# A change to a kernel

A Trainium2 kernel in Tile. Each change is traced through the code before it is run; then its result is given, and at the end why.

## The inputs

From the reference program:

~~~python
D_MODEL = 1024
BATCH = 1
SEQ = 256
DEPTH = 1
GRID_W = 64
CTX_LEN = 256
D_MIX = D_MODEL
NA_WIDTH = D_MIX // 2
NA_HEADS = 8
NA_HEAD_DIM = NA_WIDTH // NA_HEADS
NA_KH_MAX = 8
NA_KW = 16
SGU_WIDTH = D_MIX - NA_WIDTH
SGU_GROUPS = 4
SGU_GROUP_DIM = SGU_WIDTH // SGU_GROUPS
CHUNK = 128
N_EXPERTS = 32
TOP_K = 4
D_FF_EXPERT = D_MODEL
SWIGLU_LIMIT = 7.0
SWIGLU_ALPHA = 1.702
LN_EPS = 1e-5
DEEPNORM_ALPHA = (2.0 * DEPTH) ** 0.25
DEEPNORM_BETA = (8.0 * DEPTH) ** -0.25
Q_OFF = 0
K_OFF = NA_WIDTH
V_OFF = 2 * NA_WIDTH
U_OFF = 3 * NA_WIDTH
D_IN = U_OFF + 2 * SGU_WIDTH
kernel_name = "hybrid_natten_sgu_moe_dit_block"
_first_inputs = setup_inputs
_narrow_inputs = setup_inputs
~~~

## The kernel

This version passes the check below. Parts that the changes do not touch are left out, as marked.

~~~python
from contextlib import ExitStack
import concourse.bass as bass
import concourse.tile as tile
from concourse import mybir
from concourse.bass import ds
from concourse.masks import make_identity
from concourse._compat import with_exitstack
F32 = mybir.dt.float32
F32R = mybir.dt.float32r
BF16 = mybir.dt.bfloat16
I32 = mybir.dt.int32
U32 = mybir.dt.uint32
# ... lines 13 to 15 left out
P = 128
D = 1024
KT = D // P
NTOK = 256
TT = NTOK // P
H = 8
NE = 32
FF = 1024
EPS = 1e-5
# ... lines 25 to 32 stand in the diff
    tc: tile.TileContext,
    x, c, cx, c_ctx, ada_w, ada_b, w_in, rpb, sgu_ln_g, sgu_ln_b, sgu_w, sgu_b,
    w_out, ln1_g, ln1_b, ln2_g, ln2_b, router_w, router_b,
    exp_w_gu, exp_b_gu, exp_w_down, exp_b_down,
    out,
):
    nc = tc.nc
    V, S, G, PE, SP = nc.vector, nc.scalar, nc.gpsimd, nc.tensor, nc.sync
    x, cx, out = x[0], cx[0], out[0]
    ada_w, ada_b, w_in, rpb = ada_w[0], ada_b[0], w_in[0], rpb[0]
    sgu_w, sgu_b, w_out = sgu_w[0], sgu_b[0], w_out[0]
    router_w = router_w[0]
    w_gu, b_gu, w_dn, b_dn = exp_w_gu[0], exp_b_gu[0], exp_w_down[0], exp_b_down[0]
    cst = ctx.enter_context(tc.tile_pool(name="cst", bufs=1))
    uni = ctx.enter_context(tc.tile_pool(name="uni", bufs=1))
    mid2 = ctx.enter_context(tc.tile_pool(name="mid2", bufs=NB2))
    mo = ctx.enter_context(tc.tile_pool(name="mo", bufs=2))
    sm = ctx.enter_context(tc.tile_pool(name="sm", bufs=4))
# ... lines 51 to 54 left out
    def nm(s):
        uid[0] += 1
        return f"{s}_{uid[0]}"
    def mm_bank():
        return pm.tile([P, 512], F32, tag="mm", name=nm("mm"))
    def ax_bank():
        return pa.tile([P, 512], F32, tag="ax", name=nm("ax"))
    free_slots = list(range(NU))
    slot_of = {}
    def unit(name, dt=F32):
        i = free_slots.pop(0)
        t = uni.tile([P, 2048], dt, tag=f"u{i}", name=nm(name))
        slot_of[id(t)] = (i, t)
        return t
    def release(t):
        free_slots.append(slot_of.pop(id(t))[0])
    def t2(name, shape=None):
        t = mid2.tile([P, 512], F32, tag="t2", name=nm(name))
        return t if shape is None else t.rearrange("p (a n) -> p a n", a=shape)
    stream = []
    loaded = {}
    def pump(n=1, keep=0):
        while n > 0 and stream and len(free_slots) > keep:
            key, fn = stream.pop(0)
            t = unit("w")
            loaded[key] = (t, fn(t))
            n -= 1
    def weights(key):
        assert key in loaded or free_slots, (key, "no free unit")
        while key not in loaded:
            pump(1)
        return loaded[key][1]
    def done(key, refill=True):
        release(loaded.pop(key)[0])
        if refill:
            pump(1, keep=reserve[0])
    reserve = [0]
    def row_bc(src, n, parts=P):
        return bass.AP(tensor=src.tensor, offset=src.offset, ap=[[0, parts], [1, n]])
    ident = cst.tile([P, P], F32, name="ident")
# ... lines 95 to 137 stand in the diff
            v = t.rearrange("p (k n) -> p k n", n=n)
            SP.dma_start(v, src[:, col:col + n].rearrange("(k p) n -> p k n", p=P))
            return v
        return fn
# ... lines 142 to 194 left out
        G.tensor_tensor(r, r, mhalf, op=ALU.pow)
        return r
    def ln_stats(src, n):
        st = sm.tile([P, n // 512, 6], F32, tag=f"st{n}", name=nm("st"))
        for i in range(n // 512):
            V.bn_stats(st[:, i, :], src[:, i * 512:(i + 1) * 512])
        mv = sm.tile([P, 2], F32, tag="mv", name=nm("mv"))
        V.bn_aggr(mv, st)
        return mv[:, 0:1], rsqrt(mv[:, 1:2])
    lnx_u = unit("lnx")
# ... lines 205 to 214 stand in the diff
            V.scalar_tensor_tensor(nb, mu, -1.0, rs, op0=ALU.mult, op1=ALU.mult)
            S.activation(dst, src, AF.Identity, scale=rs, bias=nb)
        else:
            V.tensor_scalar(dst, src, mu, rs, op0=ALU.subtract, op1=ALU.mult)
    def ln_src(t):
        return xin[:, t, :] if t < 2 else cin[:, t - 2, :]
    st4 = {}
    def ln_head(t):
        st4[t] = ln_stats(ln_src(t), D)
    def ln_tail(t):
        src = ln_src(t)
        dst = lnx[:, t, :] if t < 2 else src
        normalise_rows(dst, src, *st4[t], t % 2)
        for hh in range(2):
            pt = ax_bank()
# ... lines 230 to 257 stand in the diff
            for r2 in range(2):
                PE.matmul(b[64 * r2:64 * r2 + 64, 0:384], flip,
# ... lines 260 to 274 stand in the diff
    G.memset(tri, 1.0)
    G.affine_select(out=tri, in_=tri, compare_op=ALU.is_gt, fill=0.0, base=0, pattern=[[1, P]],
# ... lines 277 to 297 stand in the diff
        bank = ax_bank()
        for j in range(4):
            row = (2 if j > 1 else 0) + q // 2
            off = (q % 2) * 256 + (j % 2) * P
            PE.matmul(bank[32 * j:32 * j + 32, 0:P], bsel[:, row, :], adab[:, off:off + P],
                      start=True, stop=False)
        for k in range(KT):
            for j in range(4):
                w = weights(("ada", j // 2, q))
                PE.matmul(bank[32 * j:32 * j + 32, 0:P], sT[:, k, :], w[:, k, (j % 2) * P:(j % 2 + 1) * P],
# ... lines 308 to 347 stand in the diff
        _, _, wh, wl = wsp
        for p, (st, mv) in enumerate(((hi, wh), (lo, wh), (hi, wl))):
# ... lines 350 to 369 stand in the diff
    for q in range(4):
        wsp = wsp_n
        if q == 2:
# ... lines 373 to 378 stand in the diff
            if q < 3 and kk == 0:
                pend = ada_quarter(q + 1)
        if q < 3:
            mod_quarter(q + 1, *pend)
        for kk in range(2):
# ... lines 384 to 394 stand in the diff
        S.copy(kT[:, ct, :], bank_k[ct])
    for i in range(2):
        V.tensor_scalar_mul(qT[:, 2 * i:2 * i + 2, :], bank_q[i].rearrange("p (a n) -> p a n", a=2), 0.125)
# ... lines 398 to 412 stand in the diff
    def ada_sum(k):
        w = weights(("adaB", k))
        V.scalar_tensor_tensor(accB_u, w[:, 0, :], sT[:, k, 0:1], accB_u, op0=ALU.mult, op1=ALU.add)
        done(("adaB", k))
    ada_bank = {}
    def ada_step(name, row, i):
        if i == 0:
            ada_bank[name] = ax_bank()
            for j in range(4):
                PE.matmul(ada_bank[name][32 * j:32 * j + 32, 0:256], bsel[:, row + j // 2, :],
                          adab[:, (j % 2) * 256:(j % 2) * 256 + 256], start=True, stop=False)
        w = weights((name, i))
        for kk in range(2):
            for j in range(4):
                PE.matmul(ada_bank[name][32 * j:32 * j + 32, 0:256], sT[:, 2 * i + kk, :],
# ... lines 428 to 435 stand in the diff
        wsp = wsp_n
        wsp_n = split(("ug", q + 1) if q < 3 else ("v", 0))
        for ct in range(4):
            for kk in range(2):
                prod_T(bank_u[ct // 2], (ct % 2) * 256, 256, wsp, kk, ct * P, 2 * q + kk,
                       q == 0 and kk == 0 and ct % 2 == 0, q == 3 and kk == 1 and ct % 2 == 1)
        for t in range(TT):
            for kk in range(2):
# ... lines 444 to 447 left out
    for t in range(TT):
        S.activation(gg[:, t, :], bank_g[t], AF.Gelu_apprx_tanh)
    prs, PTs = [], []
    def scores(p):
        qt, hp = p // 4, p % 4
        m0 = 2 if qt == 0 else 0
        st = sm.tile([P, 16], F32, tag="att", bufs=4, name=nm("att"))
        pr = []
        for a in range(2):
# ... lines 457 to 463 stand in the diff
            V.tensor_reduce(out=st[:, 2 + a:3 + a], in_=b[:, 256:512], axis=AX.X, op=ALU.max, negate=True)
            pr.append((t, b))
        V.tensor_tensor(st[:, 4:6], st[:, 0:2], st[:, 2:4], op=ALU.min)
        for a in range(2):
            t, b = pr[a]
            S.activation(t[:, 256:512], b[:, 256:512], AF.Exp, bias=st[:, 4 + a:5 + a], accum_out=st[:, 6 + a:7 + a])
            S.activation(t[:, 0:256], t[:, 0:256], AF.Exp, bias=st[:, 4 + a:5 + a], scale=-1.0,
                         accum_out=st[:, 8 + a:9 + a])
        prs.append(([t for t, _ in pr], st))
    def normalise(p):
        pr, st = prs[p]
# ... lines 475 to 478 left out
    def probsT(p):
        PT = []
        for t in prs[p][0]:
# ... lines 482 to 486 left out
            PT.append(o)
        PTs.append(PT)
    def att_out(p):
        qt, hp = p // 4, p % 4
        b = ax_bank()
        for kb in range(4):
            for j in range(2):
# ... lines 494 to 501 stand in the diff
        if q == 0:
            wsp_n = split(("v", 1))
            for t in range(TT):
                mu, rs = ln_stats(gg[:, t, :], 512)
                V.scalar_tensor_tensor(gg[:, t, :], gg[:, t, :], mu, slg, op0=ALU.subtract, op1=ALU.mult)
                V.scalar_tensor_tensor(gg[:, t, :], gg[:, t, :], rs, slb, op0=ALU.mult, op1=ALU.add)
        for t in range(4):
            for kk in range(4):
                prod_tok(bank_v[t], t, wsp, kk, 0, 4 * q + kk, q == 0 and kk == 0, q == 1 and kk == 3)
# ... lines 511 to 525 stand in the diff
            PE.matmul(b[:, g * P:(g + 1) * P], gg[:, t, g * P:(g + 1) * P], wsT[:, g, :],
                      start=g == 0, stop=g == 3)
        dst = catT[:, 4:8, t * P:(t + 1) * P]
        V.tensor_tensor(dst, b.rearrange("p (g n) -> p g n", g=4), sgb, op=ALU.add)
        V.tensor_tensor(dst, dst, uT[:, :, t * P:(t + 1) * P], op=ALU.mult)
    sh2 = cst.tile([P, KT], F32, name="sh2")
    sc2 = cst.tile([P, KT], F32, name="sc2")
# ... lines 533 to 542 left out
    def finish_S():
        rows = t2("rows")
# ... lines 545 to 550 left out
    def out_proj(t, n):
# ... lines 552 to 555 left out
        sl = slice(n * 512, (n + 1) * 512)
        tmp = t2("tmp")
# ... lines 558 to 560 left out
    def ln_chain(t):
        z = xin[:, t, :]
        mu, rs = ln_stats(z, D)
        V.scalar_tensor_tensor(z, z, mu, l1[:, 0, :], op0=ALU.subtract, op1=ALU.mult)
        V.scalar_tensor_tensor(z, z, rs, l1[:, 1, :], op0=ALU.mult, op1=ALU.add)
        mu, rs = ln_stats(z, D)
        normalise_rows(tM[:, t, 0:512], z[:, 0:512], mu, rs, 0)
        normalise_rows(tM[:, t, 512:D], z[:, 512:D], mu, rs, 1)
# ... lines 569 to 575 stand in the diff
        5: [lambda: ada_step("adaS", 8, 2)],
        6: [lambda: ada_step("adaS", 8, 3), finish_S],
# ... lines 578 to 585 stand in the diff
        if 0 < i <= NPR:
            normalise(i - 1)
        for f in fillers.get(i, []):
            f()
        if LOOK <= i < NPR + LOOK:
# ... lines 591 to 613 stand in the diff
            ada_step("adaG", 10, i)
        rows = t2("rows")
        S.copy(rows[:, 0:256], ada_bank["adaG"][:, 0:256])
# ... lines 617 to 623 stand in the diff
            kk = hh * 4 + k
            src = bank[:, k * P:(k + 1) * P]
            if k % 2:
                S.activation(dst[:, kk, :], src, AF.Identity, scale=sc2[:, kk:kk + 1], bias=sh2[:, kk:kk + 1])
            else:
                V.tensor_scalar(dst[:, kk, :], src, sc2[:, kk:kk + 1], sh2[:, kk:kk + 1],
                                op0=ALU.mult, op1=ALU.add)
    tT_u = [xg_u[:, 0:1024], xg_u[:, 1024:2048]]
    m8 = cst.tile([P, TT, 8], F32, name="m8")
    i8 = cst.tile([P, TT, 8], U32, name="i8")
# ... lines 634 to 641 stand in the diff
        V.max(m8[:, t, :], lg[:, t, :])
        V.max_index(i8[:, t, :], m8[:, t, :], lg[:, t, :])
        V.tensor_copy(idf[:, t, :], i8[:, t, 0:4])
        V.tensor_tensor(eq[:, t], iota0[:, None, 0:NE].to_broadcast([P, 4, NE]),
                        idf[:, t, :, None].to_broadcast([P, 4, NE]), op=ALU.is_equal)
        V.reduce_sum(msk[:, t, :], eq[:, t].rearrange("p j e -> p e j"), axis=AX.X)
        V.tensor_copy(mskb[:, t, :], msk[:, t, :])
    def gate(t):
        V.tensor_tensor(gt[:, t, :], m8[:, t, 0:4], m8[:, t, 0:1].to_broadcast([P, 4]), op=ALU.subtract)
        S.activation(gt[:, t, :], gt[:, t, :], AF.Exp, accum_out=gs_[:, t:t + 1])
        V.reciprocal(gs_[:, t:t + 1], gs_[:, t:t + 1])
# ... lines 653 to 659 stand in the diff
            pt = ax_bank()
            for k in range(4):
                PE.transpose(pt[:, k * P:(k + 1) * P], tM[:, t, (hh * 4 + k) * P:(hh * 4 + k + 1) * P], ident)
            modulate_cols(tT, pt, hh)
        b = mm_bank()
        for k in range(KT):
            PE.matmul(b[:, 0:NE], tT[:, k, :], rw[:, k, :], start=k == 0, stop=k == KT - 1)
# ... lines 667 to 679 left out
    for u in (l1_u, gg_u, cat_u):
        release(u)
    pump(NU)
    b = ax_bank()
    PE.matmul(b[:, 0:NE], tri, mskb[:, 0, :], start=True, stop=True)
    PE.matmul(b[:, NE:2 * NE], tri, mskb[:, 1, :], start=True, stop=False)
    PE.matmul(b[:, NE:2 * NE], ones_b, mskb[:, 0, :], start=False, stop=True)
# ... lines 687 to 694 stand in the diff
            V.tensor_tensor(oh[:, t], it[:, None, :].to_broadcast(shp[:1] + shp[2:]),
# ... lines 696 to 710 stand in the diff
        xg_i[0] ^= 1
        xg = xg_u[:, xg_i[0] * 1024:xg_i[0] * 1024 + 1024].rearrange("p (k n) -> p k n", k=KT)
        for hh in range(2):
            b = ax_bank()
            for t in range(TT):
                for k in range(4):
                    PE.matmul(b[:, k * P:(k + 1) * P], tM[:, t, (hh * 4 + k) * P:(hh * 4 + k + 1) * P],
                              oh[:, t, :], start=t == 0 and k == 0, stop=t == TT - 1 and k == 3)
            modulate_cols(xg, b, hh)
        b = ax_bank()
        for t in range(TT):
            PE.transpose(b[:, t * P:(t + 1) * P], ohg[:, t, :], ident)
        st = mo.tile([P, TT, P], F32, tag="sT", name=nm("sT"))
# ... lines 724 to 781 stand in the diff
        nb = cst.tile([NE, 1], BF16, name="nb")
        V.tensor_copy(nb, n1)
        b = ax_bank()
# ... lines 785 to 820 stand in the diff
                V.scalar_tensor_tensor(acc[t][:, sl], acc[t][:, sl], ALPHA, tmp, op0=ALU.mult, op1=ALU.add)
# ... lines 822 to 828 stand in the diff
                    PE.matmul(b[a * w:(a + 1) * w, :], xg[:, half * 4 + k, a * w:(a + 1) * w],
                              weights((gid, part, j, half, a))[:, k, :], start=False, stop=half == 1 and k == 3)
            for a in range(n):
                done((gid, part, j, half, a))
        return b
    def swiglu_gate(b):
        gtile = t2("gate")
        V.tensor_scalar_min(gtile, b, 7.0)
        sgm = t2("sgm")
        S.activation(sgm, gtile, AF.Sigmoid, scale=1.702)
        V.tensor_tensor(gtile, gtile, sgm, op=ALU.mult)
# ... lines 840 to 843 left out
        V.scalar_tensor_tensor(lt, lt, 1.0, gtile, op0=ALU.add, op1=ALU.mult)
# ... lines 845 to 863 left out
    def scatter(ys, st):
        for nn in range(2):
            for t in range(TT):
                b = ax_bank()
                PE.matmul(b, st[:, t, :], ys[nn], start=True, stop=True)
                sl = acc[t][:, nn * 512:(nn + 1) * 512]
                V.tensor_tensor(sl, sl, b, op=ALU.add)
    def group(n, gid, xg, sel, st, before=None, mid=None):
# ... lines 872 to 897 left out
    def prep(ranks):
        a, n = ranks[0], len(ranks)
        oh = make_oh(pcr[:, 0, :, a:a + n], pcr[:, 1, :, a:a + n], n, P // n)
# ... lines 901 to 905 left out
    for gi, rk in enumerate(groups):
# ... lines 907 to 925 left out
        xg, st = cur
        pending = group(n, gi, xg, sel_now, st, before, mid)
        if nxt:
            cur, sel_now = box["g"], box["sel"]
    pending()
    n_items = nc.values_load(nit[0:1, 0:1], min_val=0, max_val=NE)
    with tc.For_i(0, n_items) as it:
# ... lines 933 to 939 stand in the diff
        group_stream("x", [(ie, 0)])
        oh = make_oh(ps_[:, 0], ps_[:, 1], 1, P)
        sel = make_sel(sc_)
        xg, st = gather(*oh)
        group(1, "x", xg, sel, st)()
    l2_u = unit("l2")
    l2g, l2b = l2_u[:, 0:D], l2_u[:, D:2 * D]
# ... lines 947 to 951 left out
        V.scalar_tensor_tensor(a, a, mu, l2g, op0=ALU.subtract, op1=ALU.mult)
        V.scalar_tensor_tensor(a, a, rs, l2b, op0=ALU.mult, op1=ALU.add)
# ... lines 954 to 958 left out
def kernel(**inputs):
# ... lines 960 to 966 left out
    for name in _INS:
        a = _np.ascontiguousarray(inputs[name])
        arrays[f"in_{name}_dram"] = a
        args.append(nc.dram_tensor(f"in_{name}_dram", a.shape, _mybir.dt.from_np(a.dtype), kind="ExternalInput").ap())
    for i, (shape, dtype) in enumerate(_OUTS):
        dt = _mybir.dt.from_np(_np.dtype(dtype))
        args.append(nc.dram_tensor(f"out_{i}_dram", shape, dt, kind="ExternalOutput").ap())
# ... lines 974 to 977 left out
~~~

## The check

Each version is built for the chip and then run in the instruction-level simulator with its race detector on. The run must end, and the outputs must be finite and agree with the reference within bounds. A version can fail by a data race, a semaphore race, a deadlock, NaN or inf, wrong values, a read of memory that it has not written, or a refusal by the build. The simulator fills memory that was never written with NaN and refuses most reads of bytes that still belong to an earlier tile. Tile gives a tile its slot at its first write; tiles of one tag take their slots in the order in which the code first writes them, while other ready work may be reordered; a deadlock over slots is found when the kernel is built.

## Change 1, to the kernel above

~~~diff
--- before.py
+++ after.py
@@ -25,8 +25,8 @@
 ALPHA = 2.0 ** 0.25
 NEG = -1.0e30
 N_SINGLE = 2
-NU = 19
-NB2 = 12
+NU = 22
+NB2 = 6
 @with_exitstack
 def hybrid_layer_kernel(
     ctx: ExitStack,
@@ -95,43 +95,47 @@
     make_identity(nc, ident)
     mhalf = cst.tile([P, 1], F32, name="mhalf")
     G.memset(mhalf, -0.5)
-    bsel = cst.tile([12, 12, 32], F32, name="bsel")
-    G.memset(bsel, 0.0)
-    G.memset(bsel[:, :, 0:2], 1.0)
-    G.affine_select(out=bsel, in_=bsel, compare_op=ALU.is_equal, fill=0.0, base=0,
-                    pattern=[[1, 12], [0, 32]], channel_multiplier=-1)
-    crow = cst.tile([32, P], F32, name="crow")
-    V.memset(crow, 0.0)
+    front_u = unit("front")
+    adab = front_u[0:12, 0:512]
+    bsel = front_u[0:12, 512:896].rearrange("p (a n) -> p a n", n=32)
+    sT = front_u[:, 896:1152].rearrange("p (k n) -> p k n", n=32)
+    crow = front_u[32:48, 0:128]
+    flip = front_u[64:128, 0:64]
+    win_ = front_u[:, 1152:1216]
+    rw = front_u[:, 1216:1472].rearrange("p (k e) -> p k e", e=NE)
+    rb = front_u[:, 1472:1504]
+    ones_f = front_u[:, 1504:1632]
+    rowsq = [front_u[:, 1632 + i * P:1632 + (i + 1) * P] for i in range(2)]
+    lg = front_u[:, 1888:1952].rearrange("p (t e) -> p t e", t=TT)
+    msk = front_u[:, 1952:2016].rearrange("p (t e) -> p t e", t=TT)
+    V.memset(ones_f, 1.0)
+    V.memset(sT, 0.0)
     SP.dma_start(crow[0:8, :], c.rearrange("o (k p) -> (o k) p", p=P))
     SP.dma_start(crow[8:16, :], c_ctx.rearrange("(k p) -> k p", p=P))
     xin_u = unit("xin")
     xin = xin_u.rearrange("p (t d) -> p t d", t=TT)
     cin_u = unit("cin")
     cin = cin_u.rearrange("p (t d) -> p t d", t=TT)
+    R_u = unit("R")
     for t in range(TT):
         SP.dma_start(xin[:, t, :], x[t * P:(t + 1) * P, :])
+    SP.dma_start(R_u[64:128, 0:2000].rearrange("p (h n) -> p h n", h=H),
+                 bass.AP(tensor=rpb.tensor, offset=rpb.offset + 76, ap=[[1, 64], [465, H], [1, 250]]))
     for t in range(TT):
         SP.dma_start(cin[:, t, :], cx[t * P:(t + 1) * P, :])
-    adab = cst.tile([12, 512], F32, name="adab")
     S.dma_start(adab, ada_b.rearrange("(r n) -> r n", n=512))
+    G.memset(flip, 1.0)
+    G.affine_select(out=flip, in_=flip, compare_op=ALU.is_equal, fill=0.0, base=-63, pattern=[[1, 64]],
+                    channel_multiplier=1)
+    G.memset(bsel, 0.0)
+    G.memset(bsel[:, :, 0:2], 1.0)
+    G.affine_select(out=bsel, in_=bsel, compare_op=ALU.is_equal, fill=0.0, base=0,
+                    pattern=[[1, 12], [0, 32]], channel_multiplier=-1)
     one_r = cst.tile([12, 1], F32, name="one_r")
     G.memset(one_r, 0.0)
     for r in (2, 3, 8, 9):
         G.affine_select(out=one_r, in_=one_r, compare_op=ALU.not_equal, fill=1.0, base=-r,
                         pattern=[[0, 1]], channel_multiplier=1)
-    flip = cst.tile([64, 64], F32, name="flip")
-    G.memset(flip, 1.0)
-    G.affine_select(out=flip, in_=flip, compare_op=ALU.is_equal, fill=0.0, base=-63, pattern=[[1, 64]],
-                    channel_multiplier=1)
-    R_u = unit("R")
-    win_ = cst.tile([P, 64], F32, name="win_")
-    G.memset(win_, 0.0)
-    for r2 in range(2):
-        q = win_[r2 * 64:r2 * 64 + 64]
-        G.affine_select(out=q[:, 0:48], in_=q[:, 0:48], compare_op=ALU.is_ge, fill=NEG,
-                        base=8, pattern=[[1, 48]], channel_multiplier=-1)
-        G.affine_select(out=q[:, 16:64], in_=q[:, 16:64], compare_op=ALU.is_gt, fill=NEG,
-                        base=8 - 16, pattern=[[-1, 48]], channel_multiplier=1)
     def col_piece(src, col, n):
         def fn(t):
             k = 2048 // n
@@ -205,10 +209,13 @@
     lnx = lnx_u.rearrange("p (t d) -> p t d", t=TT)
     lnT_u = [unit("lnT") for _ in range(2)]
     lnT = [u.rearrange("p (k n) -> p k n", k=4) for u in lnT_u]
-    pump(3)
-    SP.dma_start(R_u[0:64, 0:2000].rearrange("p (h n) -> p h n", h=H),
-                 bass.AP(tensor=rpb.tensor, offset=rpb.offset + 76, ap=[[1, 64], [465, H], [1, 250]]))
-    pump(2)
+    T2_u = [unit("T2") for _ in range(2)]
+    T2 = [u[:, 0:1536].rearrange("p (h m n) -> p h m n", h=4, m=6) for u in T2_u]
+    hi_u = [unit("hi", F32R) for _ in range(2)]
+    lo_u = [unit("lo", F32R) for _ in range(2)]
+    wsp_u = [(unit("whi", F32R), unit("wlo", F32R)) for _ in range(2)]
+    mix_u = unit("mix")
+    pump(NU)
     def normalise_rows(dst, src, mu, rs, on_act):
         if on_act:
             nb = sm.tile([P, 1], F32, tag="nb", name=nm("nb"))
@@ -230,28 +237,15 @@
             for k in range(4):
                 PE.transpose(pt[:, k * P:(k + 1) * P], dst[:, (hh * 4 + k) * P:(hh * 4 + k + 1) * P], ident)
             S.copy(lnT[hh][:, :, t * P:(t + 1) * P], pt.rearrange("p (k n) -> p k n", n=P))
-    sg = cst.tile([32, P], F32, name="sg")
-    sT = cst.tile([P, KT, 32], F32, name="sT")
-    S.activation(sg, crow, AF.Exp, scale=-1.0)
-    ln_head(0)
-    ln_head(1)
-    for t in range(4):
-        ln_tail(t)
-        if t < 2:
-            ln_head(t + 2)
-    V.tensor_scalar_add(sg, sg, 1.0)
-    V.reciprocal(sg, sg)
-    V.tensor_mul(sg, sg, crow)
     pT = ax_bank()
-    PE.transpose(pT[:, 0:32], sg, ident[0:32, 0:32])
-    V.memset(sT, 0.0)
-    V.tensor_copy(sT[:, :, 0:2], pT[:, 0:16].rearrange("p (i k) -> p k i", i=2))
-    V.tensor_scalar_add(adab, adab, one_r)
-    release(cin_u)
-    release(lnx_u)
-    T2_u = [unit("T2") for _ in range(2)]
-    T2 = [u[:, 0:1536].rearrange("p (h m n) -> p h m n", h=4, m=6) for u in T2_u]
-    r0_ = R_u[0:64, 0:64]
+    PE.transpose(pT[:, 0:16], crow, ident[32:48, 32:48])
+    sg = sm.tile([P, 2, 16], F32, tag="sg", bufs=1, name="sg")
+    S.activation(sg[:, 0, :], pT[:, 0:16], AF.Exp, scale=-1.0)
+    V.tensor_scalar_add(sg[:, 0, :], sg[:, 0, :], 1.0)
+    V.reciprocal(sg[:, 1, :], sg[:, 0, :])
+    V.tensor_tensor(sT[:, :, 0:2].rearrange("p k i -> p i k"), sg[:, 1, :].rearrange("p (i k) -> p i k", i=2),
+                    pT[:, 0:16].rearrange("p (i k) -> p i k", i=2), op=ALU.mult)
+    r0_ = R_u[64:128, 0:64]
     def flip_heads(hs):
         for h in hs:
             b = ax_bank()
@@ -260,15 +254,23 @@
                           bass.AP(tensor=r0_.tensor, offset=r0_.offset + h * 250 + (1 - r2) * 31,
                                   ap=[list(r0_.ap[0]), [31, 6], [1, 64]]), start=True, stop=True)
             S.copy(T2[h // 4][:, h % 4], b[:, 0:384].rearrange("p (m n) -> p m n", m=6))
-    rsel = cst.tile([P, 4, P], F32, name="rsel")
-    G.memset(rsel, 1.0)
-    for j in range(4):
-        G.affine_select(out=rsel[:, j, :], in_=rsel[:, j, :], compare_op=ALU.is_equal, fill=0.0,
-                        base=-32 * j, pattern=[[0, P]], channel_multiplier=1)
-    iota0 = cst.tile([P, P], F32, name="iota0")
-    G.iota(iota0, pattern=[[1, P]], base=0, channel_multiplier=0, allow_small_or_imprecise_dtypes=True)
-    iota1 = cst.tile([P, P], F32, name="iota1")
-    G.iota(iota1, pattern=[[1, P]], base=1, channel_multiplier=0, allow_small_or_imprecise_dtypes=True)
+    ln_head(0)
+    ln_head(1)
+    ln_tail(0)
+    flip_heads(range(0, 2))
+    ln_tail(1)
+    ln_head(2)
+    flip_heads(range(2, 4))
+    ln_tail(2)
+    ln_head(3)
+    flip_heads(range(4, H))
+    ln_tail(3)
+    V.tensor_scalar_add(adab, adab, one_r)
+    for u in (cin_u, lnx_u, R_u):
+        release(u)
+    iotas = cst.tile([P, P + 1], F32, name="iotas")
+    G.iota(iotas, pattern=[[1, P + 1]], base=0, channel_multiplier=0, allow_small_or_imprecise_dtypes=True)
+    iota0, iota1 = iotas[:, 0:P], iotas[:, 1:P + 1]
     ecol = cst.tile([NE, 1], F32, name="ecol")
     G.iota(ecol, pattern=[[0, 1]], base=0, channel_multiplier=1, allow_small_or_imprecise_dtypes=True)
     tri = cst.tile([P, P], BF16, name="tri")
@@ -277,21 +279,26 @@
                     channel_multiplier=-1)
     ones_b = cst.tile([P, P], BF16, name="ones_b")
     G.memset(ones_b, 1.0)
-    keyb = cst.tile([NE, NE], F32, name="keyb")
+    keyb = cst.tile([P, NE], F32, name="keyb")
     G.iota(keyb, pattern=[[-1, NE]], base=NE - 1, channel_multiplier=0, allow_small_or_imprecise_dtypes=True)
     G.iota(keyb[:, 0:2], pattern=[[-1, 2]], base=65536 + NE - 1, channel_multiplier=0,
            allow_small_or_imprecise_dtypes=True)
-    keyc = cst.tile([NE, 1], F32, name="keyc")
-    G.iota(keyc, pattern=[[0, 1]], base=NE - 1, channel_multiplier=-1, allow_small_or_imprecise_dtypes=True)
-    G.iota(keyc[0:2, :], pattern=[[0, 1]], base=65536 + NE - 1, channel_multiplier=-1,
-           allow_small_or_imprecise_dtypes=True)
+    keyc = cst.tile([P, 1], F32, name="keyc")
+    first2 = cst.tile([P, 2], F32, name="first2")
+    for r in range(4):
+        q = slice(r * NE, (r + 1) * NE)
+        G.iota(keyc[q, :], pattern=[[0, 1]], base=NE - 1, channel_multiplier=-1,
+               allow_small_or_imprecise_dtypes=True)
+        G.iota(keyc[r * NE:r * NE + 2, :], pattern=[[0, 1]], base=65536 + NE - 1, channel_multiplier=-1,
+               allow_small_or_imprecise_dtypes=True)
+        G.memset(first2[q, :], 0.0)
+        G.affine_select(out=first2[q, :], in_=first2[q, :], compare_op=ALU.not_equal, fill=1.0, base=0,
+                        pattern=[[-1, 2]], channel_multiplier=1)
     capc = cst.tile([NE, 1], F32, name="capc")
     G.memset(capc, 64.0)
     if N_SINGLE:
         G.memset(capc[0:2 + N_SINGLE, :], 128.0)
         G.memset(capc[0:2, :], 64.0)
-    hi_u = [unit("hi", F32R) for _ in range(2)]
-    lo_u = [unit("lo", F32R) for _ in range(2)]
     hi = [u.rearrange("p (k n) -> p k n", k=4) for u in hi_u]
     lo = [u.rearrange("p (k n) -> p k n", k=4) for u in lo_u]
     def ada_quarter(q):
@@ -308,40 +315,59 @@
                           start=False, stop=k == KT - 1)
         for i in range(2):
             done(("ada", i, q))
-        rows = sm.tile([P, P], F32, tag="rowsq", bufs=2, name=nm("rowsq"))
+        rows = rowsq[q % 2]
         V.tensor_copy(rows, bank[:, 0:P])
         return bank, rows
+    kq_u = []
+    def mod_begin(bank, rows):
+        PE.transpose(bank[:, P:2 * P], rows, ident)
+        md = sm.tile([P, 4, 2], F32, tag="mdq", bufs=2, name=nm("mdq"))
+        V.tensor_copy(md, bank[:, P:2 * P].rearrange("p (j r) -> p j r", j=4)[:, :, 0:2])
+        return md
+    def mod_hi(q, jj, md):
+        u, k = q // 2, (q % 2) * 2 + jj
+        for i in range(2):
+            sl = lnT[u][:, k, i * 256:(i + 1) * 256]
+            V.tensor_scalar(sl, sl, md[:, 2 + jj, i:i + 1], md[:, jj, i:i + 1], op0=ALU.mult, op1=ALU.add)
+        S.copy(hi[u][:, k, :], lnT[u][:, k, :])
+    def mod_lo(q, jj):
+        u, k = q // 2, (q % 2) * 2 + jj
+        V.tensor_tensor(lo[u][:, k, :], lnT[u][:, k, :], hi[u][:, k, :].bitcast(F32), op=ALU.subtract)
     def mod_quarter(q, bank, rows):
-        PE.transpose(bank[:, P:2 * P], rows, ident)
-        pv = bank[:, P:2 * P].rearrange("p (j r) -> p j r", j=4)
-        md = sm.tile([P, 4, 2], F32, tag="mdq", bufs=2, name=nm("mdq"))
-        V.tensor_copy(md, pv[:, :, 0:2])
-        u, k0 = q // 2, (q % 2) * 2
+        md = mod_begin(bank, rows)
         for jj in range(2):
-            for i in range(2):
-                sl = lnT[u][:, k0 + jj, i * 256:(i + 1) * 256]
-                V.tensor_scalar(sl, sl, md[:, 2 + jj, i:i + 1], md[:, jj, i:i + 1], op0=ALU.mult, op1=ALU.add)
-            S.copy(hi[u][:, k0 + jj, :], lnT[u][:, k0 + jj, :])
+            mod_hi(q, jj, md)
         for jj in range(2):
-            V.tensor_tensor(lo[u][:, k0 + jj, :], lnT[u][:, k0 + jj, :],
-                            hi[u][:, k0 + jj, :].bitcast(F32), op=ALU.subtract)
-    wsp_u = [(unit("whi", F32R), unit("wlo", F32R)) for _ in range(2)]
+            mod_lo(q, jj)
+        if q % 2:
+            release(lnT_u[q // 2])
+            kq_u.append(unit("kq"))
     wsp_i = [0]
-    def split(key):
+    def split_hi(w, av, k):
+        S.copy(av[:, k], w[:, k])
+    def split_lo(w, av, bv, k):
+        V.tensor_tensor(bv[:, k], w[:, k], av[:, k].bitcast(F32), op=ALU.subtract)
+    def split_at(key):
         w = weights(key)
         k = w.shape[1]
         a, b = wsp_u[wsp_i[0]]
         wsp_i[0] ^= 1
-        av, bv = (z.rearrange("p (k n) -> p k n", k=k) for z in (a, b))
-        S.copy(av, w)
-        V.tensor_tensor(bv, w, av.bitcast(F32), op=ALU.subtract)
+        return w, *(z.rearrange("p (k n) -> p k n", k=k) for z in (a, b))
+    def split(key):
+        w, av, bv = split_at(key)
+        n = w.shape[1] // 2
+        for i in range(2):
+            ks = slice(i * n, (i + 1) * n)
+            split_hi(w, av, ks)
+            split_lo(w, av, bv, ks)
         done(key)
-        return a, b, av, bv
+        return None, None, av, bv
     def h_at(part, k, a, b):
         return part[k // 4][:, k % 4, a:b]
-    def prod_T(bank, o, n, wsp, kk, c0, k, first, last):
+    def prod_T(bank, o, n, wsp, kk, c0, k, first, last, passes=range(3)):
         _, _, wh, wl = wsp
-        for p, (st, mv) in enumerate(((wh, hi), (wh, lo), (wl, hi))):
+        for p in passes:
+            st, mv = ((wh, hi), (wh, lo), (wl, hi))[p]
             PE.matmul(bank[:, o:o + n], st[:, kk, c0:c0 + P], h_at(mv, k, 0, n),
                       start=first and p == 0, stop=last and p == 2)
     def prod_tok(bank, t, wsp, kk, c0, k, first, last):
@@ -350,20 +376,37 @@
             PE.matmul(bank, h_at(st, k, t * P, (t + 1) * P), mv[:, kk, c0:c0 + 512],
                       start=first and p == 0, stop=last and p == 2)
     pend = ada_quarter(0)
-    wsp_n = split(("qk", 0))
-    mod_quarter(0, *pend)
-    flip_heads(range(0, 3))
+    w0, w0h, w0l = split_at(("qk", 0))
+    split_hi(w0, w0h, slice(0, 1))
+    md = mod_begin(*pend)
+    mod_hi(0, 0, md)
+    split_lo(w0, w0h, w0l, slice(0, 1))
+    mod_lo(0, 0)
+    mod_hi(0, 1, md)
+    split_hi(w0, w0h, slice(1, 2))
+    mod_lo(0, 1)
+    split_lo(w0, w0h, w0l, slice(1, 2))
+    done(("qk", 0))
+    wsp_n = (None, None, w0h, w0l)
+    G.memset(win_, 0.0)
+    for r2 in range(2):
+        q = win_[r2 * 64:r2 * 64 + 64]
+        G.affine_select(out=q[:, 0:48], in_=q[:, 0:48], compare_op=ALU.is_ge, fill=NEG,
+                        base=8, pattern=[[1, 48]], channel_multiplier=-1)
+        G.affine_select(out=q[:, 16:64], in_=q[:, 16:64], compare_op=ALU.is_gt, fill=NEG,
+                        base=8 - 16, pattern=[[-1, 48]], channel_multiplier=1)
+    for u in range(2):
+        q = T2_u[u][:, 0:1536].rearrange("p (a n) -> p a n", n=64)
+        G.tensor_tensor(q, q, win_[:, None, :].to_broadcast([P, 24, 64]), op=ALU.add)
+    sgb = mix_u[:, 0:512].rearrange("p (g n) -> p g n", g=4)
+    slg, slb = mix_u[:, 512:1024], mix_u[:, 1024:1536]
+    wsT = mix_u[:, 1536:2048].rearrange("p (g n) -> p g n", g=4)
     wsg = t2("wsg", 4)
     SP.dma_start(wsg, sgu_w.rearrange("g i j -> i g j"))
-    sgb = t2("sgb", 4)
-    SP.dma_start(sgb.rearrange("p g n -> p (g n)"), row_bc(sgu_b, 512))
-    slg = t2("slg")
+    SP.dma_start(mix_u[:, 0:512], row_bc(sgu_b, 512))
     SP.dma_start(slg, row_bc(sgu_ln_g, 512))
-    slb = t2("slb")
     SP.dma_start(slb, row_bc(sgu_ln_b, 512))
-    rw = cst.tile([P, KT, NE], F32, name="rw")
     SP.dma_start(rw, router_w.rearrange("(k p) e -> p k e", p=P))
-    rb = cst.tile([P, NE], F32, name="rb")
     SP.dma_start(rb, row_bc(router_b, NE))
     bank_k = [mm_bank() for _ in range(4)]
     bank_q = [ax_bank() for _ in range(2)]
@@ -373,6 +416,12 @@
             reserve[0] = 2
         wsp_n = split(("qk", q + 1) if q < 3 else ("ug", 0))
         for kk in range(2):
+            if q == 0 and kk == 0:
+                for p in (0, 2, 1):
+                    for ct in range(4):
+                        prod_T(bank_k[ct], 0, 512, wsp, 0, 512 + ct * P, 0, p == 0, False, (p,))
+                pend = ada_quarter(1)
+                continue
             for ct in range(4):
                 prod_T(bank_k[ct], 0, 512, wsp, kk, 512 + ct * P, 2 * q + kk, q == 0 and kk == 0,
                        q == 3 and kk == 1)
@@ -384,11 +433,8 @@
             for ct in range(4):
                 prod_T(bank_q[ct // 2], (ct % 2) * 256, 256, wsp, kk, ct * P, 2 * q + kk,
                        q == 0 and kk == 0 and ct % 2 == 0, q == 3 and kk == 1 and ct % 2 == 1)
-    for u in lnT_u:
-        release(u)
-    kT_u = unit("kT")
+    kT_u, qu_u = kq_u
     kT = kT_u.rearrange("p (c n) -> p c n", c=4)
-    qu_u = unit("qu")
     qu = qu_u.rearrange("p (a c n) -> p a c n", a=2, c=4)
     qT, uT = qu[:, 0], qu[:, 1]
     for ct in range(4):
@@ -398,15 +444,7 @@
     pt = ax_bank()
     for g in range(4):
         PE.transpose(pt[:, g * P:(g + 1) * P], wsg[:, g, :], ident)
-    flip_heads(range(3, H))
-    release(R_u)
-    for u in range(2):
-        q = T2_u[u][:, 0:1536].rearrange("p (a n) -> p a n", n=64)
-        G.tensor_tensor(q, q, win_[:, None, :].to_broadcast([P, 24, 64]), op=ALU.add)
-    wsT = t2("wsT", 4)
     S.copy(wsT, pt.rearrange("p (k n) -> p k n", n=P))
-    ones_f = cst.tile([P, P], F32, name="ones_f")
-    G.memset(ones_f, 1.0)
     accB_u = unit("accB")
     G.memset(accB_u, 0.0)
     SP.dma_start(accB_u[0:1, :], ada_b[2048:4096].rearrange("(o n) -> o n", o=1))
@@ -428,8 +466,10 @@
                           w[:, kk, j * 256:(j + 1) * 256], start=False, stop=i == 3 and kk == 1)
         done((name, i))
     gg_u = unit("gg")
+    reserve[0] = 0
     gg = gg_u[:, 0:1024].rearrange("p (t n) -> p t n", n=512)
     g1 = gg_u[:, 1024:2048]
+    pump(NU)
     bank_u = [ax_bank() for _ in range(2)]
     bank_g = [mm_bank() for _ in range(2)]
     for q in range(4):
@@ -457,7 +497,7 @@
             h, r0 = 2 * hp + a, 64 * a
             b = mm_bank()
             PE.matmul(b, qT[r0:r0 + 64, hp, qt * P:(qt + 1) * P], kT[r0:r0 + 64, hp, :], start=True, stop=True)
-            t = t2("pr")
+            t = pr_ring[2 * p + a & 7]
             V.tensor_tensor_reduce(out=t[:, 0:256], in0=b[:, 0:256],
                                    in1=T2[h // 4][:, h % 4, m0:m0 + 4, :].rearrange("p m n -> p (m n)"),
                                    scale=-1.0, scalar=-NEG, op0=ALU.add, op1=ALU.min, accum_out=st[:, a:a + 1])
@@ -494,8 +534,11 @@
                 PE.matmul(b[64 * j:64 * j + 64, 0:P], vv[:, kb, (2 * hp + j) * 64:(2 * hp + j) * 64 + 64],
                           PTs[p][j][:, kb, :], start=kb == 0, stop=kb == 3)
         S.copy(catT[:, hp, qt * P:(qt + 1) * P], b[:, 0:P])
-    vv_u = unit("vv")
-    vv = vv_u.rearrange("p (t n) -> p t n", n=512)
+    pr_ring = []
+    def ring_unit():
+        u = unit("pr")
+        pr_ring.extend(u[:, i * 512:(i + 1) * 512] for i in range(4))
+        return u
     bank_v = [mm_bank() if t < 2 else ax_bank() for t in range(4)]
     for q in range(2):
         wsp = wsp_n
@@ -511,15 +554,21 @@
         ada_sum(4 + 2 * q)
         ada_sum(5 + 2 * q)
         if q == 0:
+            for u in wsp_u[wsp_i[0]]:
+                release(u)
+            vv_u = unit("vv")
+            vv = vv_u.rearrange("p (t n) -> p t n", n=512)
+            pr_u = [ring_unit()]
             scores(0)
     for t in range(4):
         S.copy(vv[:, t, :], bank_v[t])
-    for u in hi_u + lo_u + list(wsp_u[0]) + list(wsp_u[1]):
+    for u in hi_u + lo_u + list(wsp_u[1 - wsp_i[0]]):
         release(u)
-    reserve[0] = 3
-    pump(4, keep=3)
+    pr_u.append(ring_unit())
     cat_u = unit("catT")
     catT = cat_u.rearrange("p (k n) -> p k n", k=KT)
+    reserve[0] = 0
+    pump(NU)
     def sgu(t):
         b = ax_bank()
         for g in range(4):
@@ -569,7 +618,7 @@
     LOOK = 2
     NPR = 8
     fillers = {
-        1: [lambda: sgu(0), lambda: sgu(1)],
+        1: [lambda: sgu(0), lambda: sgu(1), lambda: release(mix_u)],
         2: [finish_B],
         3: [lambda: ada_step("adaS", 8, 0)],
         4: [lambda: ada_step("adaS", 8, 1)],
@@ -578,8 +627,6 @@
         7: [lambda: out_proj(0, 0)],
         8: [lambda: out_proj(0, 1)],
     }
-    reserve[0] = 0
-    pump(NU)
     for i in range(NPR + LOOK + 1):
         if 0 < i < NPR:
             scores(i)
@@ -591,23 +638,21 @@
             probsT(i - LOOK)
         if i >= LOOK + 1:
             att_out(i - LOOK - 1)
-    for u in T2_u + [kT_u, qu_u, vv_u]:
+    for u in T2_u + [kT_u, qu_u, vv_u] + pr_u:
         release(u)
     l1_u = unit("l1")
     l1 = l1_u.rearrange("p (a n) -> p a n", a=2)
     SP.dma_start(l1[:, 0, :], row_bc(ln1_g, D))
     SP.dma_start(l1[:, 1, :], row_bc(ln1_b, D))
-    bg_u = unit("bgu")
-    bgu = [bg_u[0:NE, i * FF:(i + 1) * FF] for i in range(2)]
-    SP.dma_start(bg_u[0:NE, :], b_gu)
+    bgu = cst.tile([P, 512], F32, name="bgu")
+    bdn = cst.tile([P, 256], F32, name="bdn")
+    for r in range(4):
+        SP.dma_start(bgu[r * NE:(r + 1) * NE, :], b_gu[:, r * 512:(r + 1) * 512])
+        SP.dma_start(bdn[r * NE:(r + 1) * NE, :], b_dn[:, r * 256:(r + 1) * 256])
     xg_u = unit("xg")
-    g2_u = unit("g2")
-    g2 = g2_u[:, 0:D]
-    bdn = g2_u[0:NE, D:2 * D]
-    SP.dma_start(bdn, b_dn)
+    g2 = cst.tile([P, D], F32, name="g2")
     tM_u = unit("tM")
     tM = tM_u.rearrange("p (t d) -> p t d", t=TT)
-    reserve[0] = 0
     pump(NU)
     def finish_G():
         for i in range(4):
@@ -617,7 +662,9 @@
         for n in range(2):
             b = mm_bank()
             for j in range(2):
-                PE.matmul(b[:, j * 256:(j + 1) * 256], rsel[:, 2 * n + j, :], rows[:, 0:256], start=True, stop=True)
+                r = 32 * (2 * n + j)
+                PE.matmul(b[:, j * 256:(j + 1) * 256], ones_f[r:r + 1, :], rows[r:r + 1, 0:256],
+                          start=True, stop=True)
             S.copy(g2[:, n * 512:(n + 1) * 512], b)
     def modulate_cols(dst, bank, hh):
         for k in range(4):
@@ -634,8 +681,7 @@
     idf = cst.tile([P, TT, 4], F32, name="idf")
     gt = cst.tile([P, TT, 4], F32, name="gt")
     gs_ = cst.tile([P, TT], F32, name="gs_")
-    eq = cst.tile([P, TT, 4, NE], F32, name="eq")
-    msk = cst.tile([P, TT, NE], F32, name="msk")
+    eq = t2("eq")[:, 0:TT * 4 * NE].rearrange("p (t j e) -> p t j e", t=TT, j=4)
     mskb = cst.tile([P, TT, NE], BF16, name="mskb")
     comb = cst.tile([P, TT, NE], F32, name="comb")
     def choose(t):
@@ -653,7 +699,6 @@
         V.tensor_scalar_mul(gt[:, t, :], gt[:, t, :], gs_[:, t:t + 1])
         V.tensor_tensor(eq[:, t], eq[:, t], gt[:, t, :, None].to_broadcast([P, 4, NE]), op=ALU.mult)
         V.reduce_sum(comb[:, t, :], eq[:, t].rearrange("p j e -> p e j"), axis=AX.X)
-    lg = cst.tile([P, TT, NE], F32, name="lg")
     def route(t):
         tT = tT_u[t].rearrange("p (k n) -> p k n", n=P)
         for hh in range(2):
@@ -687,8 +732,10 @@
     pm1 = cst.tile([P, TT, NE], F32, name="pm1")
     V.scalar_tensor_tensor(pm1, b[:, 0:2 * NE].rearrange("p (t e) -> p t e", t=TT), 1.0, msk,
                            op0=ALU.add, op1=ALU.mult)
+    release(front_u)
+    pump(NU)
     def make_oh(pos, cmb, n, w, between=None):
-        oh = mo.tile([P, TT, n, w], F32, tag="oh", name=nm("oh"))
+        oh = mo.tile([P, TT, n, w], F32, tag="oh", bufs=1, name=nm("oh"))
         shp = [P, TT, n, w]
         it = iota1[:, 0:w]
         for t in range(TT):
@@ -696,15 +743,15 @@
                             pos[:, t, :, None].to_broadcast(shp[:1] + shp[2:]), op=ALU.is_equal)
         if between:
             between()
-        ohg = mo.tile([P, TT, n, w], F32, tag="ohg", name=nm("ohg"))
+        ohg = mo.tile([P, TT, n, w], F32, tag="ohg", bufs=1, name=nm("ohg"))
         for t in range(TT):
             V.tensor_tensor(ohg[:, t], oh[:, t],
                             cmb[:, t, :, None].to_broadcast(shp[:1] + shp[2:]), op=ALU.mult)
         return (oh.rearrange("p t n w -> p t (n w)"), ohg.rearrange("p t n w -> p t (n w)"))
     def make_sel(perm):
         n = perm.shape[1]
-        sel = mo.tile([NE, n, P // n], F32, tag="sel", name=nm("sel"))
-        V.tensor_copy(sel, perm[:, :, None].to_broadcast([NE, n, P // n]))
+        sel = mo.tile([P, n, P // n], F32, tag="sel", name=nm("sel"))
+        V.tensor_copy(sel, perm[:, :, None].to_broadcast([P, n, P // n]))
         return sel.rearrange("e n w -> e (n w)")
     xg_i = [0]
     def gather(oh, ohg):
@@ -724,58 +771,67 @@
         S.copy(st, b[:, 0:TT * P].rearrange("p (k n) -> p k n", n=P))
         return xg, st
     g0 = make_oh(pm1[:, :, 0:2], comb[:, :, 0:2], 2, 64, lambda: gate(1))
-    sel_first = make_sel(ident[0:NE, 0:2])
+    sel_first = make_sel(first2)
     cur = gather(*g0)
-    cc = cst.tile([NE, 1], F32, name="cc")
-    kr = cst.tile([NE, NE], F32, name="kr")
-    kc = cst.tile([NE, 1], F32, name="kc")
-    rank = cst.tile([NE, 1], F32, name="rank")
-    perm = cst.tile([NE, NE], F32, name="perm")
+    cc = cst.tile([P, 1], F32, name="cc")
+    kr = cst.tile([P, NE], F32, name="kr")
+    kc = cst.tile([P, 1], F32, name="kc")
+    rank = cst.tile([P, 1], F32, name="rank")
+    perm = cst.tile([P, NE], F32, name="perm")
     ordi = cst.tile([1, NE], I32, name="ordi")
-    pcT = cst.tile([NE, 2, NTOK], F32, name="pcT")
+    pcT = cst.tile([P, 2, NTOK], F32, name="pcT")
     pcr = cst.tile([P, 2, TT, NE], F32, name="pcr")
     def by_rank(dst, mat):
         b = ax_bank()
         for a in range(2):
             for t in range(TT):
-                PE.matmul(b[:, (a * TT + t) * NE:(a * TT + t + 1) * NE], pcT[:, a, t * P:(t + 1) * P], mat,
+                PE.matmul(b[:, (a * TT + t) * NE:(a * TT + t + 1) * NE], pcT[0:NE, a, t * P:(t + 1) * P], mat,
                           start=True, stop=True)
         V.tensor_copy(dst, b[:, 0:2 * TT * NE].rearrange("p (a t e) -> p a t e", a=2, t=TT))
     def rank_experts():
+        msk4 = mid2.tile([P, TT, 4, NE], BF16, tag="t2", name="msk4")
+        V.tensor_copy(msk4, mskb[:, :, None, :].to_broadcast([P, TT, 4, NE]))
         b = ax_bank()
         for t in range(TT):
             PE.matmul(b[:, 0:NE], ones_b, mskb[:, t, :], start=t == 0, stop=t == TT - 1)
         for t in range(TT):
-            PE.matmul(b[0:NE, 64:65], mskb[:, t, :], ones_b[:, 0:1], start=t == 0, stop=t == TT - 1)
-        V.tensor_copy(cc, b[0:NE, 64:65])
-        V.scalar_tensor_tensor(kr, b[0:NE, 0:NE], 32.0, keyb, op0=ALU.mult, op1=ALU.add)
+            PE.matmul(b[:, 64:65], msk4[:, t].rearrange("p r e -> p (r e)"), ones_b[:, 0:1],
+                      start=t == 0, stop=t == TT - 1)
+        V.tensor_copy(cc, b[:, 64:65])
+        V.scalar_tensor_tensor(kr, b[:, 0:NE], 32.0, keyb, op0=ALU.mult, op1=ALU.add)
         V.scalar_tensor_tensor(kc, cc, 32.0, keyc, op0=ALU.mult, op1=ALU.add)
         V.tensor_scalar(kr, kr, kc, None, op0=ALU.is_gt)
         V.reduce_sum(rank, kr, axis=AX.X)
-        V.tensor_scalar(perm, iota0[0:NE, 0:NE], rank, None, op0=ALU.is_equal)
-        b = ax_bank()
-        PE.matmul(b[0:1, 0:NE], ecol, perm, start=True, stop=True)
+        V.tensor_scalar(perm, iota0[:, 0:NE], rank, None, op0=ALU.is_equal)
+        b = ax_bank()
+        PE.matmul(b[0:1, 0:NE], ecol, perm[0:NE, :], start=True, stop=True)
         V.tensor_copy(ordi, b[0:1, 0:NE])
-        b = ax_bank()
-        for t in range(TT):
-            PE.transpose(b[0:NE, t * P:(t + 1) * P], pm1[:, t, :], ident)
-        for t in range(TT):
-            PE.transpose(b[0:NE, (TT + t) * P:(TT + t + 1) * P], comb[:, t, :], ident)
-        V.tensor_copy(pcT, b[0:NE, :].rearrange("p (a n) -> p a n", a=2))
-        by_rank(pcr, perm)
+        pc4 = t2("pc4").rearrange("p (a t r e) -> p a t r e", a=2, t=TT, r=4)
+        V.tensor_copy(pc4[:, 0], pm1[:, :, None, :].to_broadcast([P, TT, 4, NE]))
+        V.tensor_copy(pc4[:, 1], comb[:, :, None, :].to_broadcast([P, TT, 4, NE]))
+        b = ax_bank()
+        for a in range(2):
+            for t in range(TT):
+                PE.transpose(b[:, (a * TT + t) * P:(a * TT + t + 1) * P],
+                             pc4[:, a, t].rearrange("p r e -> p (r e)"), ident)
+        V.tensor_copy(pcT, b.rearrange("p (a n) -> p a n", a=2))
+        by_rank(pcr, perm[0:NE, :])
     itm = cst.tile([P, 2, TT, NE], F32, name="itm")
-    prs_ = cst.tile([NE, NE], F32, name="prs_")
+    prs_ = cst.tile([P, NE], F32, name="prs_")
     iei = cst.tile([1, NE], I32, name="iei")
     nit = cst.tile([1, 1], I32, name="nit")
     def overflow_tables():
-        b = ax_bank()
-        PE.matmul(b[0:NE, 0:1], perm, cc, start=True, stop=True)
-        PE.transpose(b[0:NE, 64:64 + NE], perm, ident[0:NE, 0:NE])
-        prT = cst.tile([NE, NE], F32, name="prT")
-        V.tensor_copy(prT, b[0:NE, 64:64 + NE])
-        ov = cst.tile([NE, 1], F32, name="ov")
+        tmp = t2("ovf")
+        prT, bc = tmp[0:NE, 0:P], tmp[0:NE, P:2 * P]
+        A, B, ov, n1, s0, s1 = (tmp[0:NE, 256 + i * NE:256 + i * NE + w]
+                                for i, w in enumerate((NE, NE, 1, 1, 1, 1)))
+        base = tmp[:, 480:512]
+        b = ax_bank()
+        PE.matmul(b[0:NE, 0:1], perm[0:NE, :], cc[0:NE, :], start=True, stop=True)
+        PE.transpose(b[0:NE, 64:64 + NE], perm[0:NE, :], ident[0:NE, 0:NE])
+        V.tensor_copy(prT.rearrange("p (r e) -> p r e", r=4),
+                      b[0:NE, 64:64 + NE].rearrange("p (o e) -> p o e", o=1).to_broadcast([NE, 4, NE]))
         V.tensor_tensor(ov, b[0:NE, 0:1], capc, op=ALU.subtract)
-        n1 = cst.tile([NE, 1], F32, name="n1")
         V.tensor_scalar(n1, ov, 0.0, None, op0=ALU.is_gt)
         V.tensor_scalar(ov, ov, 128.0, None, op0=ALU.is_gt)
         V.tensor_tensor(n1, n1, ov, op=ALU.add)
@@ -785,36 +841,33 @@
         PE.matmul(b[0:NE, 0:1], tri[0:NE, 0:NE], nb, start=True, stop=True)
         PE.matmul(b[0:1, 8:9], nb, ones_b[0:NE, 0:1], start=True, stop=True)
         V.tensor_copy(nit, b[0:1, 8:9])
-        s0 = cst.tile([NE, 1], F32, name="s0")
         V.tensor_copy(s0, b[0:NE, 0:1])
-        s1 = cst.tile([NE, 1], F32, name="s1")
         V.tensor_tensor(s1, s0, n1, op=ALU.add)
-        A = cst.tile([NE, NE], F32, name="selA")
-        B = cst.tile([NE, NE], F32, name="selB")
         V.tensor_scalar(A, iota0[0:NE, 0:NE], s0, None, op0=ALU.is_ge)
         V.tensor_scalar(B, iota0[0:NE, 0:NE], s1, None, op0=ALU.is_lt)
         V.tensor_tensor(A, A, B, op=ALU.mult)
         V.scalar_tensor_tensor(s0, s0, -128.0, capc, op0=ALU.mult, op1=ALU.add)
-        bc = cst.tile([NE, P], F32, name="bcb")
         V.tensor_copy(bc, s0.to_broadcast([NE, P]))
         b = ax_bank()
         PE.matmul(b[:, 0:NE], bc, A, start=True, stop=True)
-        PE.matmul(b[0:NE, 64:64 + NE], prT, A, start=True, stop=True)
-        V.tensor_copy(prs_, b[0:NE, 64:64 + NE])
-        base = cst.tile([P, NE], F32, name="base")
+        PE.matmul(b[:, 64:64 + NE], prT, A, start=True, stop=True)
+        V.tensor_copy(prs_, b[:, 64:64 + NE])
         V.scalar_tensor_tensor(base, iota0[:, 0:NE], 128.0, b[:, 0:NE], op0=ALU.mult, op1=ALU.add)
-        by_rank(itm, prs_)
+        by_rank(itm, prs_[0:NE, :])
         for t in range(TT):
             V.tensor_tensor(itm[:, 0, t, :], itm[:, 0, t, :], base, op=ALU.subtract)
         b = ax_bank()
-        PE.matmul(b[0:1, 0:NE], ecol, prs_, start=True, stop=True)
+        PE.matmul(b[0:1, 0:NE], ecol, prs_[0:NE, :], start=True, stop=True)
         V.tensor_copy(iei, b[0:1, 0:NE])
     acc = [xin[:, t, :] for t in range(TT)]
     def acc_init():
         for t in range(TT):
             for n in range(2):
                 b = mm_bank()
-                PE.matmul(b, pcT[:, 1, t * P:(t + 1) * P], bdn[:, n * 512:(n + 1) * 512], start=True, stop=True)
+                for i in range(2):
+                    r = slice((2 * n + i) * NE, (2 * n + i + 1) * NE)
+                    PE.matmul(b[:, i * 256:(i + 1) * 256], pcT[r, 1, t * P:(t + 1) * P], bdn[r, :],
+                              start=True, stop=True)
                 sl = slice(n * 512, (n + 1) * 512)
                 tmp = t2("tmp")
                 V.tensor_tensor(tmp, b, g2[:, sl], op=ALU.mult)
@@ -822,7 +875,8 @@
     def gu_step(n, gid, part, j, xg, sel):
         w = P // n
         b = mm_bank()
-        PE.matmul(b, sel, bgu[part][:, j * 512:j * 512 + 512], start=True, stop=False)
+        r = slice((2 * part + j) * NE, (2 * part + j + 1) * NE)
+        PE.matmul(b, sel[r, :], bgu[r, :], start=True, stop=False)
         for half in range(2):
             for k in range(4):
                 for a in range(n):
@@ -933,7 +987,7 @@
         ps_ = mo.tile([P, 2, TT, 1], F32, tag="ipos", bufs=1, name="ipos")
         for a in range(2):
             V.tensor_copy(ps_[:, a], itm[:, a, :, ds(it, 1)])
-        sc_ = mo.tile([NE, 1], F32, tag="isel", bufs=1, name="isel")
+        sc_ = mo.tile([P, 1], F32, tag="isel", bufs=1, name="isel")
         V.tensor_copy(sc_, prs_[:, ds(it, 1)])
         ie = mo.tile([1, 1], I32, tag="iexp", bufs=1, name="iexp")
         V.tensor_copy(ie, iei[0:1, ds(it, 1)])
~~~

### Trace

1. Hunks in order.
- `NU` 19→22, `NB2` 12→6: pools `uni`, `mid2`.
- New unit `front_u` holds adab, bsel, sT, crow (partitions 32:48), flip (64:128), win_, rw, rb, ones_f, rowsq, lg, msk. The R DMA moves up, to partitions 64:128.
- T2, hi, lo, wsp, mix units are taken early, then `pump(NU)`.
- SiLU moves after the transpose; `flip_heads` interleaves with LN.
- `rsel` goes; `iotas` merged; keyb, keyc, first2 on 128 partitions.
- `mod_quarter` and `split` are cut in pieces; each `kq_u` unit is taken as an lnT unit is released.
- First K matmuls reordered (0, 2, 1); sgb, slg, slb, wsT move to `mix_u`.
- `pr` moves to a ring of two units; `vv` allocated later.
- bgu and bdn become four 32-partition blocks; `finish_G`, `acc_init`, `gu_step` use row slices.
- `eq`, `msk4`, `pc4`, `ovf` join tag `t2`; `oh`, `ohg` get `bufs=1`.

2. SBUF per partition. `uni` goes 19×8192 → 180224 B (+24576); `mid2` 24576 → 12288 (−12288).
Removed from `cst`: bsel 1536, crow 512, adab 2048, flip 256, win_ 256, sg 512, sT 1024, rsel 2048, one iota about 512, rw 1024, rb 128, ones_f 512, eq 1024, msk 256, lg 256, overflow tables about 1150: about 13050.
Added to `cst`: bgu 2048, bdn 1024, g2 4096, first2 small: about 7200. `oh` and `ohg` save 2048, `rowsq` 1024, `sg` adds 128.
Net growth is about 3.5 KiB. Some lines are left out and the total is not formed here; refusal for space stays open.

3. `front_u` layout. Columns 512:896, 896:1152, up to 1952:2016 are disjoint and below 2048. In columns 0:512, adab uses partitions 0:12, crow 32:48, flip 64:128, so no overlap. Both crow DMAs cover all 16 rows before the transpose, so the removed memset is not needed. `V.memset(sT, 0.0)` precedes the write of `sT[:, :, 0:2]`. The transpose operands `crow` and `ident[32:48, 32:48]` both start at 32; `flip` and `r0_` both at 64. The sT multiply has one PSUM input, `pT`.

4. Unit count. Before the first `pump(NU)`: front, xin, cin, R, lnx, 2 lnT, 2 T2, 2 hi, 2 lo, 4 wsp, mix = 18, leaving 4 for weights; three more are freed after `ln_tail(3)`. Each `unit("kq")` follows a `release`, so a slot exists. At `q == 2`, `reserve[0] = 2` serves accB and gg. In the v loop at q=0, two wsp slots are released and `vv` and the first ring unit take two. After the loop 6 are released and 2 taken. The stream order is in lines left out.

5. Is the right wsp pair released? Splits run qk0..3, ug0..3, v0, v1 on pairs 0,1,0,1,…; v0 is the ninth (pair 0), v1 the tenth (pair 1), leaving `wsp_i[0]` = 0. At q=0 `wsp_u[0]` is released after its `prod_tok` reads; pair 1 goes after the loop. Correct.

6. Is lnT released early? `mod_quarter(1)` finishes `lnT[0]` (quarters 0 and 1), `mod_quarter(3)` finishes `lnT[1]`; later matmuls read only hi and lo. Quarter 0 is done by hand with both `jj`. `kq_u` holds two entries at the unpack.

7. Reordered K group. `first = p == 0` gives `start` only on pass 0 of each `bank_k[ct]`, a separate bank per ct; passes 2 and 1 accumulate. `continue` skips the old `ada_quarter(q + 1)` call, and `pend = ada_quarter(1)` replaces it.

8. The ring. `2 * p + a & 7` parses as `(2p + a) & 7`. p=0 uses 0,1, which exist after the first `ring_unit()`. p=4 overwrites 0,1 at i=4; `probsT(0)` read them at i=2. p=7 writes 6,7 at i=7, after `probsT(3)` at i=5. With six `t2` slots, PT holds two pairs (4) plus `rows` or `tmp`; the allocation lines are left out.

9. Replicated tables. keyc and first2 are built per 32-partition block; the partition term of `iota` must restart at each slice for `base=NE - 1` to be right, as `win_` relies on with r2=1. The Trainium skill does not say which index is used. `cc`, `kr`, `perm`, `pcT`, `prs_` are written on all 128 partitions before `sel[r, :]` or `pcT[r, …]` read them. `bgu` block `2*part + j` holds `b_gu` columns `part*1024 + j*512`, matching the old slice.

10. `finish_G`. For n=0, j=0 gives r=0 and j=1 gives r=32:
`PE.matmul(b[:, j * 256:(j + 1) * 256], ones_f[r:r + 1, :], rows[r:r + 1, 0:256], start=True, stop=True)`.
The old operand `rsel[:, 2 * n + j, :]` spanned all 128 rows. The new operands start at partitions 0 and 32 (n=1: 64 and 96), so the two matmuls run in different row tiles. Both write one bank `b`, columns 0:256 and 256:512, on all 128 partitions. Does anything separate them? They are adjacent on PE, touch disjoint bytes, and both read `rows` from one `S.copy`; Tile gives two TensorE writes queue order only. The Trainium skill, "PSUM — Partial Sum Buffer", states that different row tiles cannot access one bank at the same time, that software must synchronise them, and that such a pair raises the collision error. The Trainium skill, "TensorE: Matmul & The Clock Gate", states that matmuls in distinct row groups run concurrently. No printed line waits between them: an unordered same-bank pair.

11. `acc_init` repeats the pattern: for n=0, i=0 uses rows 0:32, i=1 rows 32:64, both into `b` at columns 0:256 and 256:512. Values would be right (`bdn` block `2n + i` is columns `n*512 + i*256`), but the bank conflict is the same.

12. `gu_step`. The bias matmul now uses a 32-row tile at 0, 32, 64 or 96, followed by 128-row accumulating matmuls on the same bytes; the full tile overlaps its rows, so this is a lesser risk. In `scores`, rows 0 and 64 go to separate banks. In `overflow_tables`, all operands start at partition 0.

13. `oh`/`ohg` with one slot: each `make_oh` feeds a `gather` that reads both; the ordering in `prep` is partly left out. `release(front_u)` follows the `pm1` read of `msk`, and `rank_experts` uses `mskb`. `finish_G` reads `ones_f` from `front_u`; its call site is left out.

14. Weighing. The row-tile pairs in `finish_G` and `acc_init` share a bank on every schedule with no wait, and `finish_G` is met first. A space refusal or slot deadlock would come earlier, at build, but neither follows from the printed lines. The forecast is a PSUM bank conflict between two TensorE row tiles.

Verdict before the run: it fails with a data race (chance of passing: 30 in 100).

### Result

The version failed with a data race.

~~~text
PsumBankConflict: PSUM bank conflict (core 0): PE WRITE(mm_240_1766) and the earlier PE WRITE(mm_240_1766) both use PSUM bank 1, partitions 0-31, and nothing orders them: the earlier instruction is PE instruction #918 and engine PE is only synchronized with PE instructions through #917. PSUM collision: two Tensor Engine matmuls from different row tiles (stationary operands at SBUF partitions 0 and 32, tiling mode 32x128) write the same PSUM bank quadrant (partitions 0-127 and 0-127) without ordering. The PE array runs different row tiles of one tiling mode concurrently; on trn2 this is NRT error 1004 (PSUM_COLLISION) at 4 or more fp32 columns per matmul and silently wrong sums at 1-2 columns.
Prior Instruction I-1767 :  PE Matmult wait:S[Activation_49]>=127 out=[dt.float32@mm_240_1766_set:[[512, 128], [1, 256]]] in=[dt.float32@rows_239_1764_set:[[512, 1], [1, 256]], dt.float32@front_1_85_set+1504:[[2048, 1], [1, 128]]] start_tensor_calc=True stop_tensor_calc=True tile_size=(32, 128) tile_position=(0, 0) 
Current Instruction I-1768 :  PE Matmult out=[dt.float32@mm_240_1766_set+256:[[512, 128], [1, 256]]] in=[dt.float32@rows_239_1764_set+16384:[[512, 1], [1, 256]], dt.float32@front_1_85_set+67040:[[2048, 1], [1, 128]]] start_tensor_calc=True stop_tensor_calc=True tile_size=(32, 128) tile_position=(32, 0)  update:S[PE_49]+=2
~~~

## Trying a fix

Step 10 found this fault, and step 11 its twin in `acc_init`. I-1767 reads `rows` and `ones_f` at partition 0 and writes columns 0:256 of `mm_240_1766`; I-1768 reads both at partition 32 and writes from +256. Each row tile needs its own bank, at both places.

~~~diff
--- before.py
+++ after.py
@@ -660,11 +660,9 @@
         rows = t2("rows")
         S.copy(rows[:, 0:256], ada_bank["adaG"][:, 0:256])
-        for n in range(2):
+        for n in range(4):
             b = mm_bank()
-            for j in range(2):
-                r = 32 * (2 * n + j)
-                PE.matmul(b[:, j * 256:(j + 1) * 256], ones_f[r:r + 1, :], rows[r:r + 1, 0:256],
-                          start=True, stop=True)
-            S.copy(g2[:, n * 512:(n + 1) * 512], b)
+            r = 32 * n
+            PE.matmul(b[:, 0:256], ones_f[r:r + 1, :], rows[r:r + 1, 0:256], start=True, stop=True)
+            S.copy(g2[:, n * 256:(n + 1) * 256], b[:, 0:256])
     def modulate_cols(dst, bank, hh):
         for k in range(4):
@@ -863,13 +861,11 @@
     def acc_init():
         for t in range(TT):
-            for n in range(2):
+            for n in range(4):
                 b = mm_bank()
-                for i in range(2):
-                    r = slice((2 * n + i) * NE, (2 * n + i + 1) * NE)
-                    PE.matmul(b[:, i * 256:(i + 1) * 256], pcT[r, 1, t * P:(t + 1) * P], bdn[r, :],
-                              start=True, stop=True)
-                sl = slice(n * 512, (n + 1) * 512)
-                tmp = t2("tmp")
-                V.tensor_tensor(tmp, b, g2[:, sl], op=ALU.mult)
+                r = slice(n * NE, (n + 1) * NE)
+                PE.matmul(b[:, 0:256], pcT[r, 1, t * P:(t + 1) * P], bdn[r, :], start=True, stop=True)
+                sl = slice(n * 256, (n + 1) * 256)
+                tmp = t2("tmp")[:, 0:256]
+                V.tensor_tensor(tmp, b[:, 0:256], g2[:, sl], op=ALU.mult)
                 V.scalar_tensor_tensor(acc[t][:, sl], acc[t][:, sl], ALPHA, tmp, op0=ALU.mult, op1=ALU.add)
     def gu_step(n, gid, part, j, xg, sel):
~~~

Each bank tile now takes one matmul from one row tile, and its next user waits for the copy or multiply that empties it. Blocks 0 to 3 still cover columns 0:1024 of `g2` and `acc`. `finish_G` takes four `mm` tiles instead of two, `acc_init` eight `mm` and eight `t2` tiles instead of four each. All are short-lived, so a slot deadlock is unlikely. No SBUF space is added. A later hidden fault, for example in `gu_step` or the item loop, is the main risk. Chance of passing: 77 in 100.

The patched version passed the check.

The run confirms that `finish_G` and `acc_init` are accepted with one row tile per bank, and that the extra `mm` and `t2` tiles bring no deadlock; the patched version was not run on a chip. The patch cures the fault and keeps the row slices. It gives up the 512-column copies and multiplies for twice as many of 256 columns. The `acc_init` hunk was not tested alone, so that it was needed is not proven by a run.

## Why change 1 failed

The deciding rule stands in the message and in the PSUM page that step 10 cites, which agree: different row tiles of one tiling mode may not access one bank quadrant at once, and software must order them. Disjoint columns do not help. The earlier kernel used `rsel[:, 2 * n + j, :]` over all 128 rows, so both matmuls shared one row tile and queue order was enough.

A chip would be harmed too: the same page gives error 1004 from 4 fp32 columns up, and these matmuls write 256.

The trace in hindsight. Step 10 decided it and holds. Step 11 applies the same rule to `acc_init`, where no run reported a conflict. Step 14's "`finish_G` is met first" rested on a left-out call site; the message confirms it. The run of the failing version already settled the open doubts on space (step 2) and on a slot deadlock, since the build accepted the kernel. Steps 4, 8 and 13 rested partly on left-out lines, and step 9 left the `iota` index open. The patched version keeps those lines and step 12's `gu_step`, which clears them in the simulator only.

To carry over. When a change replaces a 128-row matmul operand by slices that start at partitions 0, 32, 64 or 96, list which of those matmuls write the same PSUM bank. Two different row tiles of one tiling mode that write the same 32-partition quadrant of a bank need separate banks, or a wait or an explicit drain that orders them, even when their columns are disjoint.
